# A change to a kernel

A Trainium2 kernel in Tile. Each change is traced through the code before it is run; then its result is given, and at the end why.

## The inputs

From the reference program:

~~~python
D_MODEL = 1024
BATCH = 1
SEQ = 2048
DEPTH = 2
GRID_W = 64
CTX_LEN = 256
N_MIXERS = 2
RMS_EPS = 1e-6
RW_HEAD = 64
RW_WIDTH = D_MODEL
RW_HEADS = RW_WIDTH // RW_HEAD
W_LORA = 64
A_LORA = 64
RW_IN_COLS = 4 * RW_WIDTH + 2 * (W_LORA + A_LORA)
RW_MIX_COLS = 3 * RW_WIDTH + 2 * (W_LORA + A_LORA)
GN_EPS = 64e-5
DA_HEADS = 8
DA_HEAD = 64
DA_VHEAD = 2 * DA_HEAD
DA_QW = DA_HEADS * 2 * DA_HEAD
DA_VW = DA_HEADS * DA_VHEAD
DA_GW = DA_VW
DA_IN_COLS = 2 * DA_QW + DA_VW + DA_GW
SUBLN_EPS = 1e-5
ROPE_THETA = 10000.0
ROPE_FREQS = DA_HEAD // 4
Q_BLOCK = 128
N_A = (DEPTH + 1) // 2
N_B = DEPTH // 2
kernel_name = "hybrid_rwkv7_diffattn_prefix_flow_block"
_drawn_inputs = setup_inputs
def setup_inputs(seed: int = 0) -> dict:
    key = jax.random.key(seed)
    ks = jax.random.split(key, 26)
    f32 = jnp.float32
    nrm = lambda k, shape, s: jax.random.normal(k, shape, f32) * s
    D = D_MODEL
    return {
        "x": nrm(ks[0], (BATCH, SEQ, D), 1.0),
        "c": nrm(ks[1], (BATCH, D), 1.0),
        "ctx": nrm(ks[2], (BATCH, CTX_LEN, D), 1.0),
        "c_ctx": nrm(ks[3], (D,), 1.0),
        "ada_w": nrm(ks[4], (DEPTH, D, 3 * D), 0.5 * D ** -0.5),
        "ada_b": nrm(ks[5], (DEPTH, 3 * D), 0.02),
        "norm_g": 1.0 + nrm(ks[6], (DEPTH, D), 0.02),
        "rw_in": nrm(ks[7], (N_A, D, RW_IN_COLS), D ** -0.5),
        "rw_mu": jax.random.uniform(ks[8], (N_A, RW_MIX_COLS), f32),
        "rw_w0": jax.random.uniform(ks[9], (N_A, 2, RW_WIDTH), f32, minval=-6.0, maxval=-1.0),
        "rw_w2": nrm(ks[10], (N_A, 2, W_LORA, RW_WIDTH), 0.1 * W_LORA ** -0.5),
        "rw_a0": nrm(ks[11], (N_A, 2, RW_WIDTH), 0.1),
        "rw_a2": nrm(ks[12], (N_A, 2, A_LORA, RW_WIDTH), 0.1 * A_LORA ** -0.5),
        "rw_kk": 0.85 + nrm(ks[13], (N_A, RW_WIDTH), 0.05),
        "rw_ka": 1.0 + nrm(ks[14], (N_A, RW_WIDTH), 0.05),
        "rw_rk": nrm(ks[15], (N_A, RW_HEADS, RW_HEAD), 0.1),
        "rw_gn_g": 1.0 + nrm(ks[16], (N_A, RW_WIDTH), 0.02),
        "rw_gn_b": nrm(ks[17], (N_A, RW_WIDTH), 0.02),
        "rw_out": nrm(ks[18], (N_A, RW_WIDTH, D), RW_WIDTH ** -0.5),
        "da_in": nrm(ks[19], (N_B, D, DA_IN_COLS), D ** -0.5),
        "da_qn": 1.0 + nrm(ks[20], (N_B, DA_HEAD), 0.02),
        "da_kn": 1.0 + nrm(ks[21], (N_B, DA_HEAD), 0.02),
        "da_lam": nrm(ks[22], (N_B, 4, DA_HEAD), 0.1),
        "da_subln": 1.0 + nrm(ks[23], (N_B, DA_VHEAD), 0.02),
        "da_out": nrm(ks[24], (N_B, DA_VW, D), DA_VW ** -0.5),
    }
def setup_inputs(seed=0):
    import zlib
    import numpy as np
    out = dict(_drawn_inputs(seed))
    spreads = {}
    factors = {'norm_g': 6.375,
     'rw_w2': 63.92,
     'rw_a0': 7.344,
     'rw_a2': 7.547,
     'rw_gn_g': 64.0,
     'rw_gn_b': 64.0,
     'da_qn': 56.609,
     'da_kn': 64.0,
     'da_lam': 8.0,
     'da_subln': 64.0,
     'rw_kk': 8.0}
    for name, (base, spread) in spreads.items():
        noise = np.random.default_rng([zlib.crc32(name.encode()), seed]).standard_normal(out[name].shape)
        drawn = base * np.exp(spread * noise) if base else spread * noise
        out[name] = jnp.asarray(drawn.astype(out[name].dtype))
    for name, factor in factors.items():
        out[name] = (out[name] * factor).astype(out[name].dtype)
    return out
~~~

## The kernel

This version passes the check below. Parts that the changes do not touch are left out, as marked.

~~~python
import itertools
import math
from contextlib import ExitStack, contextmanager
import numpy as np
import concourse.bass as bass
import concourse.tile as tile
from concourse import mybir
from concourse.masks import make_identity
F32 = mybir.dt.float32
F32R = mybir.dt.float32r
I32 = mybir.dt.int32
AF = mybir.ActivationFunctionType
ALU = mybir.AluOpType
AX = mybir.AxisListType
PSUM = bass.MemoryType.PSUM
DRAM = bass.MemoryType.DRAM
D = 1024
NCTX = 256
NLAT = 2048
T = NCTX + NLAT
KT = 8
CH = 64
NCH = T // CH
NPAIR = 8
# ... lines 25 to 27 left out
def bcast(ap, dim, n):
    ap = ap.unsqueeze(dim)
    shape = list(ap.shape)
    shape[dim] = n
    return ap.broadcast_to(shape)
# ... lines 33 to 35 left out
def in_order(k, *engines):
# ... lines 37 to 39 left out
    last = {}
    for ins in k.nc.cur_bb.bb.instructions[start:]:
        if ins.engine in engines:
            if ins.engine in last:
                k.tc.add_manual_dep(
# ... lines 45 to 71 left out
    k.nc.vector.tensor_tensor(dst_l, ps, dst_h.bitcast(F32), op=ALU.subtract)
# ... lines 73 to 76 left out
def setup(k, st):
    nc, tc, I = k.nc, k.tc, k.I
    con = st.enter_context(tc.tile_pool(name="con", bufs=1))
# ... lines 80 to 83 left out
    with tc.tile_pool(name="p0", bufs=1) as p0, tc.tile_pool(name="p0w", bufs=3) as p0w, \
            tc.tile_pool(name="p0ps", bufs=2, space=PSUM) as pps:
        vecs = []
        for tag, lst in (("va", VEC_A), ("vb", VEC_B)):
            rows = p0.tile([128, 128], F32, name=f"rows_{tag}")
            nc.vector.memset(rows, 0.0)
            at = 0
# ... lines 91 to 98 left out
            ps = pps.tile([128, 512], F32, name="ps")
# ... lines 100 to 102 left out
            at = 0
# ... lines 104 to 110 left out
        for j, nm in enumerate((("c", 0), ("c_ctx", None))):
# ... lines 112 to 123 left out
        for c0 in range(lo, hi, width):
# ... lines 125 to 139 left out
    ps = bank()
# ... lines 141 to 155 left out
def norm_rows(k, pool, x, junk):
# ... lines 157 to 160 left out
    rs = rsqrt(k, pool, ss, 1, "nm")
    nc.vector.tensor_scalar(x, x, rs, None, op0=ALU.mult)
def flip_mod(k, layer, which, psum, xn, h, share):
    for half in range(2):
# ... lines 165 to 168 left out
    ps = psum()
# ... lines 170 to 180 left out
GROUPS = (
# ... lines 182 to 189 left out
def phase1(k):
    nc, tc, I, S = k.nc, k.tc, k.I, k.S
    vec = k.vec
    with ExitStack() as st:
# ... lines 194 to 234 left out
        bank = lambda pool, name: lambda: pool.tile([128, 512], F32, name=name)
        mmb, msb, uqb = bank(mm, "mmps"), bank(ms, "msps"), bank(uq, "uqps")
        v3 = lambda t: t.rearrange("p (a b) -> p a b", b=64)
# ... lines 238 to 249 left out
        with tc.tile_pool(name="p1a", bufs=3) as wa, tc.tile_pool(name="p1f", bufs=7) as xf:
            first = [prepare(i, xf, 4) for i in range(7)]
            acc = [uqb()]
            for j, _ in enumerate(modulation(k, 0, 0, 4, 4, lambda: wa.tile([128, 2048], F32, name="ada"), acc,
# ... lines 254 to 264 left out
        tiles = {i: prepare(i, xp, 0) for i in range(7, T // 128)}
# ... lines 266 to 278 left out
        columns = iter([c for _ in GROUPS for c in [4 * D, 4 * D + 128] +
                        [q * D + p * 128 for p in range(NPAIR) for q in (1, 0, 2, 3)]])
# ... lines 281 to 289 left out
        def project(col):
            at, wH, wL = ready.pop()
            assert at == col
            weights()
            acc = [mmb() for _ in blocks]
            for kt in range(KT):
                for wt, ht, last in ((wH, hH, False), (wH, hL, False), (wL, hH, True)):
                    for a, (b0, b1) in zip(acc, blocks):
                        nc.tensor.matmul(a[:, :b1 - b0], wt[:, kt, :], ht[:, kt, b0:b1],
                                         start=(kt == 0 and wt is wH and ht is hH), stop=(kt == KT - 1 and last))
            return acc
        def shifted(acc, mi, name, bufs=None):
            U = up.tile([128, 772], F32, name="U")
            for a, (b0, b1) in zip(acc, blocks):
                nc.scalar.copy(U[:, b0:b1], a[:, :b1 - b0])
            m = up.tile([128, 768], F32, name=name, bufs=bufs)
            at = 0
            for c0, _, n in segs:
                sl = slice(at, at + n)
                nc.gpsimd.tensor_tensor(m[:, sl], U[:, c0 - 1:c0 - 1 + n], U[:, c0 + 1:c0 + 1 + n], op=ALU.add)
                nc.scalar.activation(U[:, c0:c0 + n], U[:, c0:c0 + n], AF.Copy, scale=omu[:, mi:mi + 1])
                nc.vector.scalar_tensor_tensor(m[:, sl], m[:, sl], hmu[:, mi:mi + 1], U[:, c0:c0 + n],
                                               op0=ALU.mult, op1=ALU.add)
                at += n
            return m
        def streams(d, g, p, pc, thw, tha, kk, km, rm, uks):
            nc.gpsimd.tensor_scalar(thw, thw, -HALF_DECAY, -HALF_DECAY, op0=ALU.mult, op1=ALU.add)
            cum, mk = (thw, smask[:, :768]) if d == 0 else (thw[:, ::-1], smask[:, 768:0:-1])
            nc.vector.tensor_tensor_scan(cum, mk, cum, 0.0, ALU.mult, ALU.add)
            E1 = E1s[d]
            c3 = v3(thw)
            incl = E1[:, :, 1:65] if d == 0 else E1[:, :, 0:64]
            excl = E1[:, :, 0:64] if d == 0 else E1[:, :, 1:65]
            nc.scalar.activation(incl, c3, AF.Exp)
            E2 = up.tile([128, 12, 64], F32, name="E2", bufs=1)
            nc.scalar.activation(E2, c3, AF.Exp, scale=-1.0)
# ... lines 326 to 333 stand in the diff
            uks.append(uk)
            nc.vector.tensor_tensor(BK[:, :, 1 - d, :], v3(uk), E2, op=ALU.mult)
            nc.vector.scalar_tensor_tensor(E2, v3(tha), 1.0, E2, op0=ALU.add, op1=ALU.mult)
            nc.vector.scalar_tensor_tensor(BK[:, :, d, :], E2, 0.5, v3(kk), op0=ALU.mult, op1=ALU.mult)
            for t, nm in ((QR, "qr"), (BK, "bk")):
                yield lambda queue, t=t, nm=nm: queue.dma_start(
                    out=S[nm][d, 12 * g:12 * g + 12, :, p].rearrange("n c s t -> c n (s t)"),
                    in_=t.rearrange("c n s t -> c n (s t)"))
        w2s = []
        def lora_weights(p):
            cs = slice(p * 128, (p + 1) * 128)
            w2 = wp.tile([128, 4, 128], F32, name="w2r", bufs=1)
            for j, (nm, d) in enumerate((("rw_w2", 0), ("rw_w2", 1), ("rw_a2", 0), ("rw_a2", 1))):
                for half in range(2):
                    nc.sync.dma_start(out=w2[half * 64:half * 64 + 64, j, :], in_=I[nm][0, d, :, cs])
            w2H = wp.tile([128, 4, 128], F32R, name="w2H", bufs=1)
            w2L = wp.tile([128, 4, 128], F32R, name="w2L", bufs=1)
            split_evac(k, w2H, w2L, w2)
            w2s.append((w2H, w2L))
        gates, vtok = [None, None], None
        def bonus(p, pc, uks, rm, vm, gs, segs, out):
            nc.vector.tensor_tensor(uks[0], uks[0], uks[1], op=ALU.add)
            nc.vector.scalar_tensor_tensor(uks[0], rm, rkv[:, pc], uks[0], op0=ALU.mult, op1=ALU.mult)
            yield
            bv = vm
            for b in range(2):
                ps = msb()
                bs = slice(384 * b, 384 * b + 384)
# ... lines 362 to 365 left out
            at = 0
            for c0, t0, n in segs:
                sl = slice(at, at + n)
                nc.vector.scalar_tensor_tensor(bv[:, sl], bv[:, sl], hgb[:, pc], sg[:, c0:c0 + n],
# ... lines 370 to 375 left out
        for g in range(len(GROUPS)):
            ew, _, _, segs = GROUPS[g]
# ... lines 378 to 386 left out
            for j, nm in enumerate(("w", "a")):
# ... lines 388 to 394 left out
                for d in range(2):
                    s = sp.tile([128, 768], F32R, name=f"st_{nm}{d}")
                    me, other = (slice(0, 64), slice(64, 128)) if d == 0 else (slice(64, 128), slice(0, 64))
# ... lines 398 to 400 left out
            def lora_out(d, j, w2H, w2L, p):
                nm, bias = (("w", hw0), ("a", ha0))[j]
# ... lines 403 to 412 left out
            for p in range(NPAIR):
# ... lines 414 to 425 left out
                rm = shifted(acc, p, "rm")
# ... lines 427 to 438 left out
                kk = up.tile([128, 768], F32, name="kk", bufs=1)
# ... lines 440 to 453 left out
                def by_token(vtok):
# ... lines 455 to 463 left out
                    if p % 2 == 1:
                        for a in range(2):
                            c0 = a * 512 + (p - 1) * 64
# ... lines 467 to 469 left out
                def second():
                    tha.append(lora_out(1, 1, w2H, w2L, p))
                    if p + 1 < NPAIR:
                        lora_weights(p + 1)
                    stores = list(streams(1, g, p, pc, thw[1], tha[1], kk, km, rm, uks))
                    late = stores[1:] if end else []
                    for store in stores[:len(stores) - len(late)]:
                        store(nc.sync)
                    return late
                if end:
                    by_token(vtok)
                    late = second()
                    pending = bonus(p, pc, uks, rm, vm, gs, segs, out)
                    next(pending)
                    next(pending)
                gacc = project(3 * D + p * 128)
                sg = up.tile([128, 772], F32, name="sg", bufs=1)
                for a, (b0, b1) in zip(gacc, blocks):
                    nc.scalar.activation(sg[:, b0:b1], a[:, :b1 - b0], AF.Tanh, scale=0.5)
                    nc.vector.scalar_tensor_tensor(sg[:, b0:b1], sg[:, b0:b1], 1.0, a[:, :b1 - b0],
                                                   op0=ALU.add, op1=ALU.mult)
                gates[p % 2] = sg
                if not end:
                    vtok = by_token(vtok)
                if p < len(nxt):
                    next(tiles[nxt[p]])
                if not end:
                    second()
                    pending = bonus(p, pc, uks, rm, vm, gs, segs, out)
                    next(pending)
        for _ in pending:
            pass
        for store in late:
            store(nc.scalar)
# ... lines 504 to 606 stand in the diff
            yield
            nc.vector.transpose(Dg[LO].rearrange(ji), N[LO])
            yield
# ... lines 610 to 632 stand in the diff
                    nc.tensor.matmul(ps[e, h], Tt[m, c], U[m, c, uc], start=(h == 0), stop=True, skip_group_check=True)
# ... lines 634 to 797 stand in the diff
    for k0 in range(0, KT, kts):
        raw = raw_pool.tile([128, kts, n], F32, name="wraw")
        k.nc.sync.dma_start(out=raw, in_=src[k0 * 128:(k0 + kts) * 128].rearrange("(a p) c -> p a c", p=128))
        split_evac(k, dst_h[:, k0:k0 + kts], dst_l[:, k0:k0 + kts], raw)
def matmul_split(k, ps, sH, sL, mH, mL, k0=0, k1=KT):
    for kt in range(k0, k1):
        for s, m, last in ((sH, mH, False), (sH, mL, False), (sL, mH, True)):
            k.nc.tensor.matmul(ps, s(kt), m(kt), start=(kt == 0 and s is sH and m is mH),
                               stop=(kt == KT - 1 and last))
READ = "B A A H M0 M1 A G N B R R M2 R N A M3 B N N"
def readout(k):
    nc, tc, S = k.nc, k.tc, k.S
    with ExitStack() as st:
        pool = lambda name, bufs, **kw: st.enter_context(tc.tile_pool(name=name, bufs=bufs, **kw))
        small = pool("p3z", 2)
        op = pool("p3o", 2)
        sp = pool("p3s", 2)
        xp = pool("p3x", 3)
        yp = pool("p3y", 2)
        gp = pool("p3g", 2)
        wps = [pool(f"p3w{half}", 1) for half in range(2)]
        hp = pool("p3h", 2)
        mm = pool("p3mm", 4, space=PSUM)
        tp = pool("p3t", 4, space=PSUM)
        mmb = lambda: mm.tile([128, 512], F32, name="mmps")
        tpb = lambda: tp.tile([128, 512], F32, name="tps")
        flat = lambda t: t.rearrange("p a b -> p (a b)")
        ab = lambda t: t.rearrange("p (a b) v -> p a b v", a=2)
        gates = k.gates
        wH, wL = ([wps[half].tile([128, KT, 512], F32R, name=name) for half in range(2)] for name in ("woH", "woL"))
        def rows(i, first):
            ts = slice(128 * i, 128 * i + 128)
            of = op.tile([128, 16, 64], F32, name="of")
            ob = op.tile([128, 16, 64], F32, name="ob")
            sgg = gp.tile([128, NPAIR, 128], F32, name="sgg")
            bv = gp.tile([128, NPAIR, 128], F32, name="bv")
# ... lines 834 to 854 left out
            for half in range(2):
                hs = slice(4 * half, 4 * half + 4)
# ... lines 857 to 866 left out
        def product(i, yH, yL):
# ... lines 868 to 870 left out
            def products():
                for half in range(2):
                    ps = mmb()
                    for k0 in range(0, KT, 4):
                        matmul_split(k, ps, lambda kt: yH[:, kt], lambda kt: yL[:, kt], lambda kt: wH[half][:, kt],
                                     lambda kt: wL[half][:, kt], k0, k0 + 4)
                        yield ps
# ... lines 878 to 897 left out
        N = T // 128
# ... lines 899 to 910 left out
        def split(q):
            for j, raw in enumerate(raws.pop(q)):
                at = slice(4 * j, 4 * j + 4)
# ... lines 914 to 916 left out
        step = lambda g: next(g, None)
# ... lines 918 to 942 left out
        none = iter(())
        norms, last = none, None
        with in_order(k, *engines):
            for j in range(N + 1):
# ... lines 947 to 950 left out
                if j < N:
                    products, sums, following = product(order[j], *y)
                else:
                    products, following = none, none
# ... lines 955 to 972 left out
                norms, last = following, lambda sums=sums, ps=ps: sums(1, ps[1])
# ... lines 974 to 977 left out
def in_weights(k, pool, ready, n):
    if n % 2 == 0:
        ready.append([pool.tile([128, KT, 512], F32R, name=name) for name in ("wH", "wL")])
# ... lines 981 to 989 left out
def rope_tables():
    rows = np.repeat(np.arange(NLAT // 64), 64).astype(np.float32)
    cols = np.tile(np.arange(64), NLAT // 64).astype(np.float32)
    inv = (np.float32(10000.0) ** (-np.arange(16, dtype=np.float32) / np.float32(16))).astype(np.float32)
# ... lines 994 to 999 left out
def project1(k):
    nc, tc, I, S = k.nc, k.tc, k.I, k.S
    with ExitStack() as st:
# ... lines 1003 to 1006 left out
        rp = pool("p4t", 1)
# ... lines 1008 to 1010 left out
        for j, nm in enumerate(("da_qn", "da_kn")):
# ... lines 1012 to 1107 left out
QTL = NLAT // 128
# ... lines 1109 to 1113 left out
    nc, tc, I, S = k.nc, k.tc, k.I, k.S
# ... lines 1115 to 1117 left out
        rp = pool("p5r", 2)
        kp = pool("p5k", 2)
        qp = pool("p5q", 3)
        pp = pool("p5p", 2)
# ... lines 1122 to 1124 left out
        sc = pool("p5sc", 1, space=PSUM)
        tp = pool("p5t", 2, space=PSUM)
# ... lines 1127 to 1136 left out
        one = cp.tile([128, 1], F32, name="one")
# ... lines 1138 to 1191 left out
        tiles = {}
        def scores(n, c, between):
            h, t = divmod(n, QTL)
            qh, ql = queries[n]
            cs = slice(128 * c, 128 * c + 128)
            if c == 0:
                tiles[n] = [pp.tile([128, T], F32, name="p0", bufs=3), pp.tile([128, T], F32, name="p1")]
            m = None
            for g, (g0, g1) in enumerate(zip(GROUP, GROUP[1:])):
                s = sc.tile([128, -(-(g1 - g0) // 512) * 512], F32, name=f"sc{g}")
                for b0 in range(g0, g1, 512):
                    b1 = min(b0 + 512, g1)
                    ks = heads[h].ks[c][:, b0:b1]
                    nc.tensor.matmul(s[:, b0 - g0:b1 - g0], qh[:, cs], ks, start=True, stop=False)
                    nc.tensor.matmul(s[:, b0 - g0:b1 - g0], ql[:, cs], ks, start=False, stop=True)
                least = sp.tile([128, 1], F32, name=f"m{c}{g}")
                nc.vector.tensor_scalar(tiles[n][c][:, g0:g1], s[:, :g1 - g0], -1.0, m, op0=ALU.mult, op1=ALU.min,
                                        accum_out=least)
                m = least
                if g in between:
                    between[g]()
            return m
# ... lines 1214 to 1226 left out
        def values(n):
            h, t = divmod(n, QTL)
            H = heads[h]
            P0 = tiles.pop(n)[0]
            acc = pv.tile([128, 128], F32, name="pv")
            at = {}
            def transpose(b, eng):
                b0, b1 = BANKS[b]
                ps = tp.tile([128, 512], F32, name="tps")
                for c in range(b0, b1, 128):
                    nc.tensor.transpose(ps[:, c - b0:c - b0 + 128], P0[:, c:c + 128], k.ident)
                at[b] = ap.tile([128, 512], F32, name="at", bufs=4)
                (eng.copy if eng is nc.scalar else eng.tensor_copy)(at[b][:, :b1 - b0], ps[:, :b1 - b0])
            def product(b):
                b0, b1 = BANKS[b]
                for c in range(b0, b1, 128):
                    nc.tensor.matmul(acc, at[b][:, c - b0:c - b0 + 128], H.v[:, c // 128], start=(c == 0),
                                     stop=(c == T - 128))
            def close():
                nc.vector.tensor_copy(H.o[:, t], acc)
            def square():
                sq = sp.tile([128, 128], F32, name="sq", bufs=1)
                nc.scalar.activation(sq, H.o[:, t], AF.Square, accum_out=H.ss[:, t:t + 1])
            return transpose, product, close, square
# ... lines 1251 to 1273 left out
        N = nh * QTL
        load_head(0)
        for _ in keys(0):
            pass
        qs = [query(n) for n in range(N)]
        for _ in qs[0]:
            pass
        for _ in qs[1]:
# ... lines 1282 to 1285 left out
        none = iter(())
# ... lines 1287 to 1346 left out
    nc, tc, S = k.nc, k.tc, k.S
# ... lines 1348 to 1351 left out
        mp = pool("p6m", 1)
# ... lines 1353 to 1355 left out
        tp = pool("p6t", 3, space=PSUM)
# ... lines 1357 to 1374 left out
        def products(group, n, before):
            for half in range(2):
                cs = slice(512 * half, 512 * half + 512)
                acc = [mm.tile([128, 512], F32, name="mmps") for _ in group]
                w = D // n
                for c in range(0, 512, w):
                    before((512 * half + c) // w)
                    qs = slice(512 * half + c, 512 * half + c + w)
                    for ps, (i, (x, yH, yL)) in zip(acc, group):
                        matmul_split(k, ps[:, c:c + w], lambda kt: yH[:, kt], lambda kt: yL[:, kt],
                                     lambda kt: wH[:, kt, qs], lambda kt: wL[:, kt, qs])
                for ps, (i, (x, yH, yL)) in zip(acc, group):
                    t = sp.tile([128, 512], F32, name="gated")
                    nc.vector.tensor_tensor(t, ps, gate[:, cs], op=ALU.mult)
                    nc.vector.tensor_tensor(x[:, cs], x[:, cs], t, op=ALU.add)
            for i, (x, yH, yL) in group:
                nc.sync.dma_start(out=k.out[128 * i:128 * i + 128], in_=x)
# ... lines 1392 to 1395 left out
        first = [(i, rows(i)) for i in range(4)]
# ... lines 1397 to 1401 left out
SCRATCH = {
# ... lines 1403 to 1417 left out
def block(tc, ins, out):
    with ExitStack() as st:
        k = Ctx()
        k.nc, k.tc, k.I, k.out = tc.nc, tc, ins, out
        dram = st.enter_context(tc.tile_pool(name="scratch", bufs=1, space=DRAM))
        k.S = {name: dram.tile(shape, F32, name=f"s_{name}") for name, shape in SCRATCH.items()}
        setup(k, st)
        k.dec = k.con.tile([128, 2, NCH, NPAIR], F32, name="dec")
# ... lines 1426 to 1451 left out
~~~

## The check

Each version is built for the chip and then run in the instruction-level simulator with its race detector on. The run must end, and the outputs must be finite and agree with the reference within bounds. A version can fail by a data race, a semaphore race, a deadlock, NaN or inf, wrong values, a read of memory that it has not written, or a refusal by the build. The simulator fills memory that was never written with NaN and refuses most reads of bytes that still belong to an earlier tile. Tile gives a tile its slot at its first write; tiles of one tag take their slots in the order in which the code first writes them, while other ready work may be reordered; a deadlock over slots is found when the kernel is built. The race detector takes semaphore waits and drains, with what follows from them, as order. Queue order serves between TensorE's matmuls and transposes, except in the row-tile case below; on another engine it does not order a compute instruction's write after an earlier compute instruction's read, whatever the distance. It also counts as data races, when nothing orders them, two engines on one PSUM bank and 32-partition quadrant, reads included; two matmuls from different row tiles of one tiling mode into one bank and quadrant; and two Pool instructions in which different Q7 cores both read or both write the same 16 partitions, the cores being counted from each operand's start partition. A wait on an engine's compute instruction covers its earlier compute instructions. Most reads of SBUF or PSUM bytes last written under another tensor's name are refused, padding included.

## Change 1, to the kernel above

~~~diff
--- before.py
+++ after.py
@@ -326,8 +326,8 @@
             nc.vector.tensor_copy(k.dec[:, d, 12 * g:12 * g + 12, p], E1[:, :, 64] if d == 0 else E1[:, :, 0])
             QR = up.tile([128, 12, 2, 64], F32, name="QR")
             BK = up.tile([128, 12, 2, 64], F32, name="BK")
-            nc.vector.tensor_tensor(QR[:, :, d, :], v3(kk), excl, op=ALU.mult)
-            nc.vector.tensor_tensor(QR[:, :, 1 - d, :], v3(rm), incl, op=ALU.mult)
+            nc.vector.tensor_tensor(QR[:, :, 0, :], v3(kk), excl, op=ALU.mult)
+            nc.vector.tensor_tensor(QR[:, :, 1, :], v3(rm), incl, op=ALU.mult)
             uk = up.tile([128, 768], F32, name="uk")
             nc.scalar.activation(uk, tha, AF.Identity, scale=hka[:, pc], bias=oka[:, pc])
             nc.vector.tensor_tensor(uk, uk, km, op=ALU.mult)
@@ -504,103 +504,96 @@
 ORDER = (list(range(NCH)), list(range(NCTX // CH - 1, -1, -1)) + list(range(NCH - 1, NCTX // CH - 1, -1)))
 def causal_masks(k, pool):
     nc = k.nc
-    mk = pool.tile([128, 2, 2, 64], F32, name="causal")
+    mk = pool.tile([128, 2, 64], F32, name="causalK")
+    mp = pool.tile([128, 1, 64], F32, name="causalP")
     nc.vector.memset(mk, 1.0)
-    for d in range(2):
-        for slot in range(2):
-            strict = slot == d
-            for half in range(2):
-                v = mk[half * 64:half * 64 + 64, d, slot]
-                step = 1 if d == 0 else -1
-                nc.gpsimd.affine_select(out=v, in_=v, pattern=[[step, 64]], base=-1 if strict else 0,
-                                        channel_multiplier=-step, compare_op=ALU.is_ge, fill=0.0)
-    return mk
-MAIN = "ubgjugbcgujgc"
-TAIL = (7, 12)
-FILL = (1, 4, 7, 9)
+    nc.vector.memset(mp, 1.0)
+    for half in range(2):
+        for v, d, strict in ((mk[:, 0], 1 - half, True), (mk[:, 1], 1 - half, False), (mp[:, 0], half, False)):
+            v = v[half * 64:half * 64 + 64]
+            step = 1 if d == 0 else -1
+            nc.gpsimd.affine_select(out=v, in_=v, pattern=[[step, 64]], base=-1 if strict else 0,
+                                    channel_multiplier=-step, compare_op=ALU.is_ge, fill=0.0)
+    return mk, mp
+LEAD = 5
 def phase2(k):
     nc, tc, S = k.nc, k.tc, k.S
     ident = k.ident
     LO, HI = slice(0, 64), slice(64, 128)
-    LEAD = 9
+    half = (LO, HI)
+    other = (HI, LO)
     with ExitStack() as st:
         pool = lambda name, bufs, **kw: st.enter_context(tc.tile_pool(name=name, bufs=bufs, **kw))
-        c0 = pool("p2z", 1)
         cx = pool("p2x", 1)
-        cb = pool("p2b", 1)
-        ca = pool("p2a", 1)
         ip = pool("p2i", 1)
-        pb = pool("p2pb", LEAD // 2 + 2)
-        c2 = [pool(f"p2c{i}", 1) for i in range(3, LEAD + 2)]
-        kp = pool("p2k", 2)
-        rp = pool("p2r", 3)
-        rs = pool("p2rs", 2)
-        sc = pool("p2sc", 3, space=PSUM)
-        xo = pool("p2xo", 2, space=PSUM)
-        ch = pool("p2ch", 3, space=PSUM)
-        Xs = [cx.tile([128, 16, 64], F32, name=f"X{d}") for d in range(2)]
+        qp = pool("p2q", 2 * (LEAD + 1))
+        kp = pool("p2k", LEAD)
+        pp = pool("p2p", LEAD)
+        bp = pool("p2b", 3)
+        tp = pool("p2t", 2)
+        bt = pool("p2bt", 1)
+        rp = pool("p2r", 2)
+        sc = pool("p2sc", 2, space=PSUM)
+        xo = pool("p2xo", 1, space=PSUM)
+        ch = pool("p2ch", 2, space=PSUM)
         Tt = cx.tile([128, 32, 32], F32, name="Tt")
-        brow = (LO, HI)
-        krow = (HI, LO)
+        Dg = cx.tile([128, 32, 32], F32, name="Dg")
+        U = cx.tile([128, 32, 64], F32, name="U")
+        St = cx.tile([128, 2, NPAIR, 64], F32, name="St")
         f2 = lambda ap: ap.rearrange("p a b -> p (a b)")
         ji = "p i j -> p j i"
         wide = [128, NPAIR, 2, 64]
-        space = lambda pool, name: pool.tile(wide, F32, name=name)
-        BAs, BBs, LAs, LBs = ([space(c0, f"{name}0")] for name in ("BA", "BB", "LA", "LB"))
-        for i in range(1, LEAD + 1):
-            for ring, name in ((LAs, "LA"), (LBs, "LB"), (BAs, "BA"), (BBs, "BB")):
-                if i == 1 or ring is LAs or ring is LBs:
-                    ring.append(space(c2[i - 3] if i > 2 else cb if i == 1 and name[0] == "L" else ca, f"{name}{i}"))
-        Dg = c2[-1].tile([128, 32, 32], F32, name="Dg")
-        U = c2[-1].tile([128, 32, 64], F32, name="U")
-        def load(s):
-            d, n = s % 2, ORDER[s % 2][s // 2]
-            LA, LB = LAs[s % (LEAD + 1)], LBs[s % (LEAD + 1)]
-            BA, BB = BAs[s % 2], BBs[s % 2]
-            for t, nm, rows in ((BA, "bk", LO), (LA, "qr", LO), (BB, "bk", HI), (LB, "qr", HI)):
-                nc.sync.dma_start(out=t[rows], in_=S[nm][d, n, rows])
-            return LA, LB, BA, BB
-        def scores(d, par, loaded, A32, E, Pb):
-            LA, LB, BA, BB = loaded
-            yield LA, LB, Pb
-            br, kr = brow[d], krow[d]
-            for ab in range(2):
-                L, B = ((LA, BA), (LB, BB))[ab]
-                for q in range(2):
-                    ps = sc.tile([128, 4, 2, 64], F32, name="scps")
-                    for j in range(4):
-                        p = 4 * q + j
-                        nc.tensor.matmul(f2(ps[:, j]), f2(B[:, p]), f2(L[:, p]), start=(j == 0), stop=True,
-                                         skip_group_check=True)
-                    prs = slice(4 * q, 4 * q + 4)
-                    h0 = 8 * ab + 4 * q
-                    c0 = 16 * par + h0
-                    for blk in range(2):
-                        r = slice(br.start + 32 * blk, br.start + 32 * blk + 32)
-                        nc.scalar.copy(A32[r, :, c0:c0 + 4].rearrange("p t c -> p c t"),
-                                       ps[r, :, d, 32 * blk:32 * blk + 32])
-                    e, ec = (slice(0, 32), slice(32, 64)) if d == 0 else (slice(96, 128), slice(0, 32))
-                    nc.scalar.copy(E[e, c0:c0 + 4, :], ps[e, :, d, ec])
-                    nc.vector.tensor_tensor(L[krow[ab], prs], ps[kr], bcast(mk[kr, d], 1, 4), op=ALU.mult)
-                    nc.vector.tensor_tensor(Pb[br, h0:h0 + 4], ps[br, :, 1 - d], bcast(mk[br, d, 1 - d], 1, 4),
-                                            op=ALU.mult)
+        nch = getattr(k, "nchunk", NCH)
+        def load(pool, name, nm, d, i):
+            t = pool.tile(wide, F32, name=name)
+            nc.sync.dma_start(out=t, in_=S[nm][d, ORDER[d][i]])
+            return t
+        def values(i):
+            RS = []
+            for d in range(2):
+                t = rp.tile([128, 16, 64], F32, name=f"RS{d}")
+                n = ORDER[d][i]
+                nc.sync.dma_start(out=t[other[d]], in_=S["v"][64 * n:64 * n + 64].rearrange("t (h v) -> t h v", v=64))
+                RS.append(t)
+            return RS
+        def products(q, BK, QR, key):
+            out = [sc.tile([128, 4, 2, 64], F32, name="scps") for _ in range(2)]
+            for j in range(4):
+                for d in range(2):
+                    for ab in range(2):
+                        rows, p = half[ab], 4 * q + j
+                        nc.tensor.matmul(f2(out[ab][(other if key else half)[d], j]), BK[d][rows, p, 1 - d if key else d],
+                                         f2(QR[d][rows, p]), start=(j == 0), stop=True, skip_group_check=True)
+            return out
+        def scores_k(q, BK, QR, KS):
+            for ab, ps in enumerate(products(q, BK, QR, True)):
+                h0 = 8 * ab + 4 * q
+                nc.vector.tensor_tensor(KS[:, h0:h0 + 4], ps, bcast(mk, 1, 4), op=ALU.mult)
+        def scores_b(q, BK, QR, A, Pb, par):
+            for ab, ps in enumerate(products(q, BK, QR, False)):
+                h0 = 8 * ab + 4 * q
+                nc.scalar.copy(A[:, 16 * par + h0:16 * par + h0 + 4], ps[:, :, 0])
+                nc.vector.tensor_tensor(Pb[:, h0:h0 + 4], ps[:, :, 1], bcast(mp[:, 0], 1, 4), op=ALU.mult)
+        lanes = lambda g: slice(32 * g, 32 * g + 32)
+        def invert(A, eng):
+            N = ip.tile([128, 32, 32], F32, name="N", bufs=2)
+            for g in range(4):
+                c0 = 32 * (g % 2)
+                out = N[lanes(g)] if g < 2 else N[lanes(g)].rearrange(ji)
+                nc.vector.transpose(out, A[lanes(g), :, c0:c0 + 32].rearrange("p c t -> p t c"))
+                if g < 3:
                     yield
-        def invert(A32, eng):
-            N = ip.tile([128, 32, 32], F32, name="N", bufs=2)
-            nc.vector.transpose(N[LO], A32[LO])
-            nc.vector.transpose(N[HI].rearrange(ji), A32[HI])
             nc.gpsimd.affine_select(out=N, in_=N, pattern=[[1, 32], [-1, 32]], base=-1, channel_multiplier=0,
                                     compare_op=ALU.is_ge, fill=0.0)
-            yield N
             for m in range(1, 31):
                 t = ip.tile([128, 31 - m, m], F32, name="rank1")
                 eng.tensor_tensor(t, bcast(N[:, m + 1:32, m], 2, m), bcast(N[:, m, 0:m], 1, 31 - m), op=ALU.mult)
                 eng.tensor_tensor(N[:, m + 1:32, 0:m], N[:, m + 1:32, 0:m], t, op=ALU.subtract)
-                if m % 2 == 0:
+                if eng is nc.vector and m % 5 == 0:
                     yield
             nc.gpsimd.memset(N.rearrange("p i j -> p (i j)")[:, 0:1024:33], -1.0)
+            yield N
         def unpack(N):
-            lanes = lambda g: slice(32 * g, 32 * g + 32)
             nc.vector.transpose(Tt[lanes(0)].rearrange(ji), N[lanes(0)].rearrange(ji))
             yield
             nc.vector.transpose(Tt[lanes(3)].rearrange(ji), N[lanes(3)])
@@ -610,23 +603,24 @@
             nc.vector.transpose(Dg[HI].rearrange(ji), N[HI].rearrange(ji))
             yield
         parts = ((slice(0, 32), slice(32, 64), slice(32, 64)), (slice(96, 128), slice(64, 96), slice(0, 32)))
-        def join_rows(E, par):
+        joint = lambda: (sc if more else ch).tile([128, 16, 32], F32, name="scps" if more else "chps")
+        def join_rows(A, par):
             cs = slice(16 * par, 16 * par + 16)
-            ps = ch.tile([128, 16, 32], F32, name="chps")
+            ps = joint()
             for h in range(16):
                 c = 16 * par + h
                 for e, m, uc in parts:
-                    nc.tensor.matmul(ps[m, h], E[e, c], Tt[e, c], start=(h == 0), stop=True, skip_group_check=True)
+                    nc.tensor.matmul(ps[m, h], A[e, c, uc], Tt[e, c], start=(h == 0), stop=True, skip_group_check=True)
             for e, m, uc in parts:
                 nc.scalar.copy(Tt[m, cs], ps[m])
         def join(par):
             cs = slice(16 * par, 16 * par + 16)
             for g in range(4):
-                r = slice(32 * g, 32 * g + 32)
+                r = lanes(g)
                 nc.vector.tensor_scalar(U[r, cs, 32 * (g % 2):32 * (g % 2) + 32], Dg[r, cs], -1.0, None,
                                         op0=ALU.mult)
             yield
-            ps = ch.tile([128, 16, 32], F32, name="chps")
+            ps = joint()
             for h in range(16):
                 c = 16 * par + h
                 for e, m, uc in parts:
@@ -634,164 +628,189 @@
             for e, m, uc in parts:
                 nc.scalar.copy(U[e, cs, uc], ps[e])
             yield
-        def load_keys(q):
-            d, n = q % 2, ORDER[q % 2][q // 2]
-            t = kp.tile(wide, F32, name="BK")
-            nc.sync.dma_start(out=t, in_=S["bk"][d, n])
-            return t
-        def new_rx(i, d):
-            RX = rp.tile([128, 16, 64], F32, name="RX")
-            n = ORDER[d][i]
-            rows = S["v"][64 * n:64 * n + 64].rearrange("t (h v) -> t h v", v=64)
-            nc.sync.dma_start(out=RX[HI, 0:8], in_=rows[:, 0:8])
-            nc.sync.dma_start(out=RX[LO, 8:16], in_=rows[:, 8:16])
-            return RX
-        def turned(BK, KB):
-            for q in range(2):
-                ps = sc.tile([128, 4, 128], F32, name="scps")
+        def turned(d, BK, KB):
+            out = [ch.tile([128, 4, 128], F32, name="chps") for _ in range(2)]
+            for q, ps in enumerate(out):
                 for j in range(4):
                     nc.tensor.transpose(ps[:, j], f2(BK[:, 4 * q + j]), ident)
                 nc.scalar.copy(KB[:, 4 * q:4 * q + 4], ps.rearrange("p j (a c) -> p j a c", a=2))
-                yield
-        def chain(i, d, par, prep, KB):
-            n = ORDER[d][i]
-            LA, LB, Pb = prep
-            br, kr = brow[d], krow[d]
-            RXi = RX[d]
+        def chain(i, QR, KS, Pb, RS, KB):
             last = i + 1 == NCH
-            RS = rs.tile([128, 16, 64], F32, name="RS")
-            nc.sync.dma_start(out=RS[kr], in_=S["v"][64 * n:64 * n + 64].rearrange("t (h v) -> t h v", v=64))
-            if not last:
-                RX[d] = new_rx(i + 1, d)
-            RXn = RX[d]
-            px = []
-            for ab in range(2):
-                ps = xo.tile([128, 8, 64], F32, name="xops")
-                px.append(ps)
-                L = (LA, LB)[ab]
-                for p in range(8):
-                    for rows, slot in ((br, d), (kr, 1 - d)):
-                        nc.tensor.matmul(ps[rows, p], L[:, p, slot], RXi[:, 8 * ab + p], start=(p == 0), stop=False,
-                                         skip_group_check=True)
-                nc.scalar.copy(Xs[d][br, 8 * ab:8 * ab + 8], ps[br])
-            yield
-            pa = ch.tile([128, 8, 64], F32, name="chps")
+            par = i % 2
+            px = [[xo.tile([128, 8, 64], F32, name=f"x{ab}{d}") for d in range(2)] for ab in range(2)]
             for p in range(8):
                 for ab in range(2):
-                    h = 8 * ab + p
-                    nc.tensor.matmul(pa[brow[ab], p], U[:, 16 * par + h], Xs[d][:, h], start=(p == 0), stop=True,
-                                     skip_group_check=True)
-            for ab in range(2):
-                nc.scalar.mul(RS[br, 8 * ab:8 * ab + 8], pa[brow[ab]], -1.0)
-            yield
-            pS = ch.tile([128, 8, 64], F32, name="chps")
-            if not last:
+                    for d in range(2):
+                        h = 8 * ab + p
+                        nc.tensor.matmul(px[ab][d][:, p], f2(KS[other[d], h]), RS[d][other[d], h], start=(p == 0),
+                                         stop=False, skip_group_check=True)
+            before = nc.cur_bb.bb.instructions[-4:]
+            yield
+            QR = both(QR, i)
+            for d in range(2):
                 for p in range(8):
                     for ab in range(2):
-                        nc.tensor.matmul(pS[brow[ab], p], KB[:, p, ab], RS[:, 8 * ab + p], start=(p == 0), stop=True,
-                                         skip_group_check=True)
+                        nc.tensor.matmul(px[ab][d][:, p], f2(QR[d][half[ab], p]), St[half[ab], d, p], start=False,
+                                         stop=False, skip_group_check=True)
+                        while before:
+                            k.tc.add_manual_dep(
+                                nc.cur_bb.bb.instructions[-1], before.pop().name,
+                                mybir.DependencyInfo(mybir.DependencyClass.Sync, mybir.DependencyReason.DATA),
+                                reason="other rows of the array add to the same bank")
+                for ab in range(2):
+                    nc.scalar.copy(RS[d][half[d], 8 * ab:8 * ab + 8], px[ab][d][LO])
+            yield
+            pa = [ch.tile([128, 8, 64], F32, name="chps") for _ in range(2)]
             for ab in range(2):
                 for p in range(8):
-                    h = 8 * ab + p
-                    nc.tensor.matmul(px[ab][kr, p], Pb[br, h], RS[br, h], start=False, stop=True,
-                                     skip_group_check=True)
+                    for d in range(2):
+                        h = 8 * ab + p
+                        nc.tensor.matmul(pa[ab][half[d], p], U[half[d], 16 * par + h], RS[d][half[d], h], start=(p == 0),
+                                         stop=True, skip_group_check=True)
+            for d in range(2):
+                for ab in range(2):
+                    nc.scalar.mul(RS[d][half[d], 8 * ab:8 * ab + 8], pa[ab][half[d]], -1.0)
+            yield
+            if not last:
+                KB = both(KB, i)
+                for d in range(2):
+                    ps = ch.tile([128, 8, 64], F32, name="chps")
+                    for p in range(8):
+                        for ab in range(2):
+                            nc.tensor.matmul(ps[half[ab], p], KB[d][:, p, ab], RS[d][:, 8 * ab + p], start=(p == 0),
+                                             stop=True, skip_group_check=True)
+                    nc.vector.tensor_tensor(St[:, d], ps, St[:, d], op=ALU.add)
+                    nc.vector.tensor_tensor(St[:, d], St[:, d], bcast(k.dec[:, d, ORDER[d][i]], 2, 64), op=ALU.mult)
+            yield
             for ab in range(2):
-                rows = brow[ab]
-                hs = slice(8 * ab, 8 * ab + 8)
-                if not last:
-                    nc.vector.tensor_tensor(RXi[rows, hs], pS[rows], RXi[rows, hs], op=ALU.add)
-                    nc.vector.tensor_tensor(RXn[rows, hs], RXi[rows, hs], bcast(k.dec[rows, d, n], 2, 64), op=ALU.mult)
-                nc.scalar.copy(RS[kr, hs], px[ab][kr])
-            (nc.sync if i + 4 < NCH else nc.scalar).dma_start(
-                out=S["o"][d, 64 * n:64 * n + 64].rearrange("t (h v) -> t h v", v=64), in_=RS[kr])
-            yield
-        nq = 2 * getattr(k, "nchunk", NCH)
-        prep, tiles, loaded, keys = {}, {}, {}, {}
-        none = inv = iter(())
+                for p in range(8):
+                    for d in range(2):
+                        h = 8 * ab + p
+                        nc.tensor.matmul(px[ab][d][HI, p], Pb[half[d], h], RS[d][half[d], h], start=False, stop=True,
+                                         skip_group_check=True)
+                for d in range(2):
+                    nc.scalar.copy(RS[d][other[d], 8 * ab:8 * ab + 8], px[ab][d][HI])
+            for d in range(2):
+                n = ORDER[d][i]
+                (nc.sync if i + 2 < NCH else nc.scalar).dma_start(
+                    out=S["o"][d, 64 * n:64 * n + 64].rearrange("t (h v) -> t h v", v=64), in_=RS[d][other[d]])
+            yield
         step = lambda g: next(g, None)
-        loaded[0], loaded[1] = load(0), load(1)
-        for i in range(LEAD + 1):
-            for t, rows in ((BAs, HI), (LAs, HI), (BBs, LO), (LBs, LO)):
-                if i < len(t):
-                    nc.gpsimd.memset(t[i][rows], 0.0)
-            if i == 0:
-                mk = causal_masks(k, ca)
-        RX = []
+        none = iter(())
+        mk, mp = causal_masks(k, cx)
+        QR, KS, Pb, BK, BT, RS, KB, A = {}, {}, {}, {}, {}, {}, {}, {}
         for d in range(2):
-            RX.append(new_rx(0, d))
-            nc.gpsimd.memset(RX[d][LO, 0:8], 0.0)
-            nc.gpsimd.memset(RX[d][HI, 8:16], 0.0)
+            BK[0, d], QR[0, d] = load(bp, "BK", "bk", d, 0), load(qp, "QR", "qr", d, 0)
+        nc.gpsimd.memset(St, 0.0)
         nc.gpsimd.memset(U[32:64, :, 0:32], 0.0)
         nc.gpsimd.memset(U[64:96, :, 32:64], 0.0)
-        for d in range(2):
-            nc.gpsimd.memset(Xs[d][krow[d]], 0.0)
-        late = None
-        turn = itertools.cycle((("BK", kp), ("RS", rs)))
+        both = lambda t, i: [t[i, d] for d in range(2)]
+        turn = itertools.cycle((("RS0", rp), ("RS1", rp)))
         def spare():
             name, pool = next(turn)
             return pool.tile([128, D], F32, name=name)
+        def free():
+            return bp.tile([128, D], F32, name="BK")
+        banks = itertools.cycle(f"x{ab}{d}" for ab in range(2) for d in range(2))
         def modulations(parts, space, pool, name):
-            bank = lambda: pool.tile([128, 512], F32, name=name)
+            bank = lambda: pool.tile([128, 512], F32, name=name())
             for layer, lo, hi in parts:
                 yield from modulation(k, layer, lo, hi, 2, space, {lo // 4: bank()}, lambda: space()[0:2, :512], bank)
-        at = (nq - LEAD) % (LEAD + 1)
-        done = itertools.cycle((BAs[0], BBs[0], LAs[at], LBs[at]))
-        free = lambda: next(done).rearrange("p a b c -> p (a b c)")
         mods = [none, none]
         if k.mod:
-            mods = [modulations(((0, 4, 6), (1, 4, 6)), spare, xo, "xops"),
-                    modulations(((1, 0, 4),), free, sc, "scps")]
+            mods = [modulations(((0, 4, 6), (1, 4, 6)), spare, xo, lambda: next(banks)),
+                    modulations(((1, 0, 4),), free, sc, lambda: "scps")]
+        inv0, unp, joins, N, chains = none, none, [none, none], {}, {}
+        def first(A):
+            for N[0] in invert(A, nc.vector):
+                yield
         with in_order(k, mybir.EngineType.PE, mybir.EngineType.DVE, mybir.EngineType.Activation, mybir.EngineType.Pool):
-            for q in range(-LEAD, nq):
-                s = q + LEAD
-                b = c = g = u = j = none
-                if 0 <= q + 1 < nq:
-                    keys[q + 1] = load_keys(q + 1)
-                if q >= 0:
-                    KB = kp.tile(wide, F32, name="KB")
-                    b = turned(keys.pop(q), KB)
-                    c = chain(q // 2, q % 2, q // 2 % 2, prep.pop(q), KB)
+            for m in range(nch + LEAD):
+                i, g = m - LEAD, m // 2
+                more = m < nch
+                par = m % 2
+                def turn_keys(d):
+                    if 0 <= i + 1 < nch:
+                        KB[i + 1, d] = bt.tile(wide, F32, name=f"KB{d}")
+                        turned(d, BT.pop((i + 1, d)), KB[i + 1, d])
+                    if 0 <= i + 2 < nch:
+                        BT[i + 2, d] = load(tp, "BT", "bk", d, i + 2)
+                def fill():
+                    if not more:
+                        step(mods[1])
+                    elif i < -1:
+                        step(mods[0])
+                        step(inv0)
+                if i == -1:
+                    for gen in (mods[0], inv0):
+                        for _ in gen:
+                            pass
+                if 0 <= i + 1 < nch:
+                    RS[i + 1] = values(i + 1)
+                c = chains.pop(i, none)
                 step(c)
-                more = q >= -2 and q - q % 4 + 4 < nq
-                if more and q % 4 == 3:
-                    for par in range(2):
-                        join_rows(tiles[q // 4 + 1][1], par)
-                    j, late = join(0), join(1)
-                if more and q % 4 == 2:
-                    unp = unpack(tiles[q // 4 + 1][2])
-                    u = none if q < 0 else unp
-                if more and q % 4 == 3:
-                    u = unp
-                if q >= 0 and q % 4 == 0:
-                    j = late
-                if s < nq:
-                    if s % 4 == 0:
-                        tiles[s // 4] = [ip.tile([128, 32, 32], F32, name="A32", bufs=1),
-                                         ip.tile([128, 32, 32], F32, name="E", bufs=2), None]
-                    A32, E, _ = tiles[s // 4]
-                    if s % 2 == 0:
-                        Pb = pb.tile([128, 16, 64], F32, name="Pb")
-                    g = scores(s % 2, s // 2 % 2, loaded.pop(s), A32, E, Pb)
-                    prep[s] = step(g)
-                who = {"u": u, "j": j, "b": b, "c": c, "g": g}
-                for at, name in enumerate(MAIN):
-                    step(who[name])
-                    if name == "g":
-                        step(inv)
-                    if s >= nq and at in TAIL:
-                        step(mods[1])
-                    if -5 <= q < 0 and at in FILL:
-                        step(mods[0])
-                if q == -2:
-                    for who in (inv, inv, unp, unp, unp):
-                        step(who)
-                if 1 <= s < nq - 1:
-                    loaded[s + 1] = load(s + 1)
-                if s < nq and s % 4 == 3:
-                    inv = invert(A32, nc.vector if s < 4 else nc.gpsimd)
-                    tiles[s // 4][2] = step(inv)
-                    if s >= 4:
-                        for _ in inv:
+                if m + 1 < nch:
+                    for d in range(2):
+                        QR[m + 1, d] = load(qp, "QR", "qr", d, m + 1)
+                    BK[m + 1, 0] = load(bp, "BK", "bk", 0, m + 1)
+                group = (i + 1) // 2
+                even = i >= -1 and i % 2 == 1 and i + 1 < nch
+                odd = i >= 0 and i % 2 == 0
+                if even:
+                    unp = unpack(N.pop(group))
+                    joins = [join(0), join(1)]
+                if odd:
+                    step(joins[0])
+                if more:
+                    KS[m] = kp.tile([128, 16, 2, 64], F32, name="KS")
+                    scores_k(0, both(BK, m), both(QR, m), KS[m])
+                fill()
+                if even:
+                    step(unp)
+                step(c)
+                if more:
+                    scores_k(1, both(BK, m), both(QR, m), KS[m])
+                fill()
+                if even:
+                    step(unp)
+                step(c)
+                fill()
+                step(c)
+                fill()
+                if even:
+                    for w in range(2):
+                        join_rows(A[group], w)
+                    A.pop(group)
+                if odd:
+                    step(joins[1])
+                    step(joins[1])
+                if more:
+                    if par == 0:
+                        A[g] = ip.tile([128, 32, 64], F32, name="A", bufs=2)
+                    Pb[m] = pp.tile([128, 16, 64], F32, name="Pb")
+                    scores_b(0, both(BK, m), both(QR, m), A[g], Pb[m], par)
+                if even:
+                    step(unp)
+                turn_keys(0)
+                fill()
+                if more:
+                    scores_b(1, both(BK, m), both(QR, m), A[g], Pb[m], par)
+                    for d in range(2):
+                        del BK[m, d]
+                if m + 1 < nch:
+                    BK[m + 1, 1] = load(bp, "BK", "bk", 1, m + 1)
+                if even:
+                    step(unp)
+                    step(joins[0])
+                if 0 <= i + 1 < nch:
+                    chains[i + 1] = chain(i + 1, QR, KS.pop(i + 1), Pb.pop(i + 1), RS.pop(i + 1), KB)
+                    step(chains[i + 1])
+                turn_keys(1)
+                if more and par == 1:
+                    if g == 0:
+                        inv0 = first(A[0])
+                    else:
+                        for N[g] in invert(A[g], nc.gpsimd):
                             pass
 def split_weights(k, raw_pool, dst_h, dst_l, src, kts=4):
     n = src.shape[1]
~~~

### Trace

1. Hunks in order.
- Hunk 1: `QR` slots become fixed (0 = `kk*excl`, 1 = `rm*incl`). `BK` keeps its `d`/`1-d` slots.
- Hunk 2: masks `mk` [128,2,64] and `mp` [128,1,64]; `LEAD = 5`; new SBUF pools; PSUM pools `sc` 2, `xo` four tags × 1, `ch` 2. `products`, `scores_k`, `scores_b` handle both directions at once. `invert` reads `A` directly.
- Hunk 3: `joint()` picks `sc` or `ch`; `join_rows` reads `A[e, c, uc]`.
- Hunk 4: `turned`, `chain` with four `px` banks and a manual dep, state `St`, `modulations` through `spare`, `free`, `banks`, and a new main loop m = 0..40.

2. PSUM: 2 + 4 + 2 = 8 banks of [128,512] fp32, which fits exactly.

3. SBUF per partition; a `wide` tile is 4096 B.
- `cx`: Tt 4096, Dg 4096, U 8192, St 4096, masks 512 + 256 = 21248.
- `ip`: N 8192, A 16384, rank1 at most 16·15·4 = 960, total 25536.
- `qp` 49152, `kp` 5 × 8192 = 40960, `pp` 20480, `bp` 12288, `tp` 8192, `bt` 8192, `rp` 16384.
- Total 202432 B, about 197.7 KiB, against roughly 208 KiB usable. `k.dec` adds 2304 B. The rest of `con` is in lines left out, so the sum cannot be closed.

4. Row tiles in `products`. `rows = half[ab]` picks the row tile and `out[ab]` the bank, so each bank sees one row tile. The two `d` write different partition halves. `start=(j == 0)` comes once per half, and columns j are disjoint. Reusing a `scps` slot waits on the readers of the previous tile, which wait on its matmuls.

5. Row tiles in `chain`.
- Stage 1 writes `px[ab][d]` from rows `other[d]`; stage 2 writes it from rows `half[ab]`. These differ for (ab,d) = (0,0) and (1,1).
- `before = ...instructions[-4:]` is taken at p = 7. If the list holds one entry per matmul, these are the four banks' last writes. If it also holds weight loads, it still ends on the last stage-1 matmul, and a wait on a PE instruction covers the earlier ones.
- The Sync edge goes on the first stage-2 matmul (d=0, p=0, ab=0). Later matmuls queue behind it under `in_order`.
- `pa[ab][half[d]]` has rows `half[d]` and output `half[d]`: two row tiles in one bank, on disjoint quadrants.
- The final stage writes `px[ab][d][HI]` from rows `half[d]`. Its operand `RS[d][half[d]]` comes from `nc.scalar.mul`, after `pa`, after the copy of `px[ab][d][LO]`, after stage 2. That semaphore chain orders the change of row tile.

6. Two engines on one bank. In `scores_b`, ScalarE reads `ps[:, :, 0]` and VectorE reads `ps[:, :, 1]` of one tile; Tile serializes same-bank pairs within a tensor.

7. Pool cores. The mask selects start at partition 0 or 64. The pair on `mk` at one half uses the same start, so the same cores. `U[32:64]` and `U[64:96]` are disjoint. `memset(St)` overlaps both in partitions with other core numbering, but on different bytes; whether the detector counts that is not settled by the printed lines.

8. First writes.
- `RS[d][other[d]]` comes by DMA; `RS[d][half[d]]` is written by the stage-2 copy before `pa` reads it.
- `St` is memset. `KS`, `Pb` and `A` are written over 128 partitions for heads 0..15; `A` gets par 0 at m = 2g and par 1 at m = 2g+1, before `invert`.
- `U[LO]` columns: [0:32, 0:32] and [32:64, 32:64] from `join`, [0:32, 32:64] from `U[e, cs, uc]`, [32:64, 0:32] from the memset. `HI` mirrors this.

9. Dictionary timing, i = m − 5.
- `KB[i]` is made at iteration i−1 from `BT[i]`, loaded at i−2, and read at the third step of chain i.
- `N[0]` is filled by the last `fill()` of m = 3, before `N.pop(0)` at i = −1 (m = 4). The final `yield N` sets it. `N[1]` comes from m = 3 and is popped at m = 6.
- Chain i takes one step at creation and four in its iteration, which covers all five stages.

10. Slots.
- `QR`: chain i is created at m = i+4 and reads at m = i+5. In that iteration `step(c)` runs stage 2 before the load of `QR[i+6]`, which reuses `QR[i]`'s slots (12 = 6 chunks × 2).
- `KS[m]` with 5 slots reuses `KS[m−5]`, last read at creation in iteration m−1.
- `Pb[m]` is written after the fourth `step(c)`, the last read of `Pb[m−5]`.
- `BK` with 3 slots: `BK[m+1,1]` takes `BK[m,0]`'s slot after `scores_b(1)`.
- `A`, 2 slots: `A[2]` is first written at m = 4 in `scores_b`, after `join_rows(A[0])` in the same iteration. `A[g]` is generally written at m = 2g, after group g−2 joins at i = 2g−5.
- `N`, 2 slots, in write order: `first(A[0])` is created at m = 1 and starts writing at m = 2; `N[1]` at m = 3; `N[2]` at the end of m = 5, after `unp` finishes group 0 at m = 4 (Tt, Tt, Dg[LO], Dg[HI] in four steps).
- `px` of chain i+1 is written after chain i's output copies. `KB{d}` is rewritten after the state update.
- The generators `modulation` uses are left out; `mods[0]` drains before `values(0)` and chain 0.

11. `U` and `Tt` timing.
- At odd i, `join_rows` follows two `step(unp)`, so both `Tt` lanes are written.
- `step(joins[0])` writes U's par-0 diagonal at the end of iteration i; chain i (par 1) is complete, and chain i−1 was the last par-0 reader.
- At even i, the `odd` branch finishes `joins[0]` before the `pa` step of chain i.
- Both `joins[1]` steps come later in that iteration and serve chain i+1; the previous par-1 reader was chain i−1.
- `Dg` and `Tt` are not rewritten until i+1.

12. Values.
- Key scores land on `other[d]` from `BK` slot `1-d`. Partitions LO hold d = 1, and the mask uses `d = 1 - half`, strict for slot 0. `mp` uses `d = half`, inclusive.
- `px` LO is the `kk` part and HI the `rm` part, matching the fixed `QR` slots.
- `KB[d][:, p, ab]` has partitions (slot, t). Slot d (b) sits on `half[d]`, where `RS` holds −u; slot 1−d (k) sits on `other[d]`, where `RS` holds v.
- The state update reads v before the output copy overwrites it.
- `A[lanes(g), :, 32*(g%2):]` matches the old diagonal blocks, and `uc` matches the old `ec`.
- Accumulation: `start=(p == 0)` clears the whole bank over 128 partitions, later p overwrite, and later stages add.

13. Weighing. No fault follows from the printed lines. The riskiest new access is stage 2 adding into `px` from another row tile; the `DependencyClass.Sync` edge to `before` closes it. Remaining risks are the SBUF margin, the Pool memsets and the unseen `modulation` slot use. The forecast is a pass.

Verdict before the run: it passes the check (chance of passing: 66 in 100).

### Result

The version failed with a data race.

~~~text
PsumBankConflict: PSUM bank conflict (core 0): PE WRITE(x00_11925) and the earlier PE WRITE(x00_11925) both use PSUM bank 2, partitions 0-31, and nothing orders them: the earlier instruction is PE instruction #6407 and engine PE is only synchronized with PE instructions through #6362. PSUM collision: two Tensor Engine matmuls from different row tiles (stationary operands at SBUF partitions 64 and 0, tiling mode 64x128) write the same PSUM bank quadrant (partitions 0-127 and 0-127) without ordering. The PE array runs different row tiles of one tiling mode concurrently; on trn2 this is NRT error 1004 (PSUM_COLLISION) at 4 or more fp32 columns per matmul and silently wrong sums at 1-2 columns.
Prior Instruction I-11957 :  PE Matmult out=[dt.float32@x00_11925_set+448:[[512, 128], [1, 64]]] in=[dt.float32@RS0_11733_set+65984:[[1024, 64], [1, 64]], dt.float32@KS_11083_set+131968:[[2048, 64], [1, 128]]] start_tensor_calc=False stop_tensor_calc=False tile_size=(64, 128) tile_position=(64, 0) 
Current Instruction I-11980 :  PE Matmult out=[dt.float32@x00_11925_set:[[512, 128], [1, 64]]] in=[dt.float32@St_11055_set:[[1024, 64], [1, 64]], dt.float32@QR_11068_set:[[1024, 64], [1, 128]]] start_tensor_calc=False stop_tensor_calc=False tile_size=(64, 128) tile_position=(0, 0) 
~~~

## Trying a fix

The prior write I-11957 is stage 1's p = 7 matmul into x00 (byte +448), with RS0/KS at partition 64. The current one, I-11980, is stage 2's first, with St/QR at partition 0. It is the very instruction that got the `DependencyClass.Sync` edges to `before`, yet PE is synchronized only through #6362, short of #6407. The manual edge between two PE instructions gave no semaphore wait, and steps 5 and 13 relied on it. px[1][1] changes row tile likewise (0 to 64). A repair can supply real waits: another engine reads the bank after all eight stage-1 columns, and stage 2's write waits on that read. The ScalarE can place that read in `RS[d][half[d]]`, which stage 2's copy overwrites anyway, so no space is needed.

~~~diff
--- before.py
+++ after.py
@@ -645,5 +645,6 @@
                         nc.tensor.matmul(px[ab][d][:, p], f2(KS[other[d], h]), RS[d][other[d], h], start=(p == 0),
                                          stop=False, skip_group_check=True)
-            before = nc.cur_bb.bb.instructions[-4:]
+            for d in range(2):
+                nc.scalar.copy(RS[d][half[d], 8 * d:8 * d + 8, 0], px[d][d][LO, :, 0])
             yield
             QR = both(QR, i)
@@ -653,9 +654,4 @@
                         nc.tensor.matmul(px[ab][d][:, p], f2(QR[d][half[ab], p]), St[half[ab], d, p], start=False,
                                          stop=False, skip_group_check=True)
-                        while before:
-                            k.tc.add_manual_dep(
-                                nc.cur_bb.bb.instructions[-1], before.pop().name,
-                                mybir.DependencyInfo(mybir.DependencyClass.Sync, mybir.DependencyReason.DATA),
-                                reason="other rows of the array add to the same bank")
                 for ab in range(2):
                     nc.scalar.copy(RS[d][half[d], 8 * ab:8 * ab + 8], px[ab][d][LO])
~~~

Each copy reads one column of all eight stage-1 outputs, so it waits for p = 7. Stage 2's p = 0 write covers a byte just read, so PE waits for the ScalarE, and with it for stage 1. Banks x00 and x11 are the only two that change row tile there; the final stage is already ordered through `RS`. No tile or bank is added. The remaining risk is a second fault behind the first, in the unseen modulation or in slot timing. Chance of passing: 80 in 100.

The patched version passed the check.

The run confirms that two ScalarE reads of px between the stages supply the missing order; the patched version was not run on a chip. The patch cures the fault. It gives up the unchecked run-on of stage 2 behind stage 1 for a ScalarE round trip. Neither copy was tested alone. VectorE can also read PSUM, so it might make the reads instead. "byte +448" is wrong: the message counts fp32 elements, 7·64.

## Why change 1 failed

The check gives the rule: queue order serves between TensorE's matmuls and transposes, except between two matmuls from different row tiles of one tiling mode into one bank and quadrant. Before the change, the `px` matmuls of the first stage took all 128 rows, and the later ones from `Pb[br]` followed a chain through ScalarE's copies, `U` and `RS`. 

The Trainium skill, "PSUM — Partial Sum Buffer", agrees: writes from different row tiles of one tiling mode into one bank and quadrant collide, with an error at 4 or more fp32 columns. Three matmuls and the eight transposes of `turn_keys(1)` lie between the pair in the code, and whether the two would overlap on a chip is not shown by this run.

The trace in hindsight. Step 5 found the place: the row tiles "differ for (ab,d) = (0,0) and (1,1)". It then closed it with "The Sync edge goes on the first stage-2 matmul", and step 13 repeated that.

The assumption was that an edge marked `Sync` becomes a semaphore wait. The step asked which instructions `instructions[-4:]` holds, but never whether an edge with TensorE at both ends becomes a wait. In the printed code no other engine touches `px` between the two stages. The last bullet of the same step closed the final stage through ScalarE; no such chain existed here until the patched version added one. The closure rested on unshown builder behaviour and should have stayed open as the leading fault.

"A wait on a PE instruction covers the earlier ones" is true but presumed the wait. Steps 2 and 12 hold. The "third step" of step 9 must be counted within the chain's own iteration; it is the fourth of the chain's five.

To carry over. When matmuls from different row tiles of one tiling mode write one PSUM bank and quadrant, find a semaphore wait or a drain that orders them, such as a chain of waits through another engine. A manual `Sync` edge with TensorE at both ends is not evidence of a wait.
